# A change to a kernel

A Trainium2 kernel in raw Bass. Each change is traced through the code before it is run; then its result is given, and at the end why.

## The inputs

From the reference program:

~~~python
D_MODEL = 1024
BATCH = 1
SEQ = 4096
DEPTH = 2
N_MIXERS = 2
N_SSM_LAYERS = (DEPTH + 1) // 2
N_CONV_LAYERS = DEPTH // 2
SSM_WIDTH = D_MODEL
SSM_GROUP = 16
SSM_GROUPS = SSM_WIDTH // SSM_GROUP
SSM_STATE = 64
SSM_CHUNK = 128
DT_MIN = 0.001
DT_MAX = 0.1
CONV_WIDTH = D_MODEL
CONV_K = 3
N_GROUPS = 4
EXPERTS_PER_GROUP = 8
N_EXPERTS = N_GROUPS * EXPERTS_PER_GROUP
TOP_K = 2
D_EXPERT = D_MODEL // 2
RMS_EPS = 1e-6
kernel_name = 'hybrid_s5_shortconv_hier_moe'
_drawn_inputs = setup_inputs
def setup_inputs(seed: int = 0) -> dict:
    f32 = jnp.float32
    key = jax.random.key(seed)
    ks = jax.random.split(key, 32)
    def nrm(k, shape, scale):
        return jax.random.normal(k, shape, f32) * scale
    n_idx = jnp.arange(SSM_STATE, dtype=f32)
    ssm_shape = (N_SSM_LAYERS, SSM_GROUPS, SSM_STATE)
    return {
        'x': nrm(ks[0], (BATCH, SEQ, D_MODEL), 1.0),
        'c': nrm(ks[1], (BATCH, D_MODEL), 1.0),
        'ada_w': nrm(ks[2], (DEPTH, D_MODEL, 6 * D_MODEL), 0.1 * D_MODEL ** -0.5),
        'ada_b': nrm(ks[3], (DEPTH, 6 * D_MODEL), 0.02),
        'norm1_g': 1.0 + nrm(ks[4], (DEPTH, D_MODEL), 0.02),
        'norm2_g': 1.0 + nrm(ks[5], (DEPTH, D_MODEL), 0.02),
        'ssm_w_in': nrm(ks[6], (N_SSM_LAYERS, D_MODEL, SSM_WIDTH), D_MODEL ** -0.5),
        'ssm_lam_re': -0.5 + nrm(ks[7], ssm_shape, 0.01),
        'ssm_lam_im': math.pi * n_idx + nrm(ks[8], ssm_shape, 0.01),
        'ssm_log_dt': jax.random.uniform(ks[9], (N_SSM_LAYERS, SSM_GROUPS), f32,
                                         math.log(DT_MIN), math.log(DT_MAX)),
        'ssm_b_re': nrm(ks[10], (N_SSM_LAYERS, SSM_GROUPS, SSM_STATE, SSM_GROUP), (2 * SSM_GROUP) ** -0.5),
        'ssm_b_im': nrm(ks[11], (N_SSM_LAYERS, SSM_GROUPS, SSM_STATE, SSM_GROUP), (2 * SSM_GROUP) ** -0.5),
        'ssm_c_re': nrm(ks[12], (N_SSM_LAYERS, SSM_GROUPS, SSM_GROUP, SSM_STATE), SSM_STATE ** -0.5),
        'ssm_c_im': nrm(ks[13], (N_SSM_LAYERS, SSM_GROUPS, SSM_GROUP, SSM_STATE), SSM_STATE ** -0.5),
        'ssm_d': nrm(ks[14], (N_SSM_LAYERS, SSM_WIDTH), 1.0),
        'ssm_w_glu': nrm(ks[15], (N_SSM_LAYERS, SSM_WIDTH, 2 * D_MODEL), SSM_WIDTH ** -0.5),
        'conv_w_in': nrm(ks[16], (N_CONV_LAYERS, D_MODEL, 3 * CONV_WIDTH), D_MODEL ** -0.5),
        'conv_w': nrm(ks[17], (N_CONV_LAYERS, CONV_K, CONV_WIDTH), CONV_K ** -0.5),
        'conv_w_out': nrm(ks[18], (N_CONV_LAYERS, CONV_WIDTH, D_MODEL), CONV_WIDTH ** -0.5),
        'moe_wg': nrm(ks[19], (DEPTH, D_MODEL, N_GROUPS), D_MODEL ** -0.5),
        'moe_bg': nrm(ks[20], (DEPTH, N_GROUPS), 0.01),
        'moe_we': nrm(ks[21], (DEPTH, D_MODEL, N_EXPERTS), D_MODEL ** -0.5),
        'moe_be': nrm(ks[22], (DEPTH, N_EXPERTS), 0.01),
        'moe_w1': nrm(ks[23], (DEPTH, N_EXPERTS, D_MODEL, D_EXPERT), D_MODEL ** -0.5),
        'moe_w3': nrm(ks[24], (DEPTH, N_EXPERTS, D_MODEL, D_EXPERT), D_MODEL ** -0.5),
        'moe_w2': nrm(ks[25], (DEPTH, N_EXPERTS, D_EXPERT, D_MODEL), D_EXPERT ** -0.5),
        'final_g': 1.0 + nrm(ks[26], (D_MODEL,), 0.02),
    }
def setup_inputs(seed=0):
    import zlib
    import numpy as np
    out = dict(_drawn_inputs(seed))
    spreads = {}
    factors = {}
    for name, (base, spread) in spreads.items():
        noise = np.random.default_rng([zlib.crc32(name.encode()), seed]).standard_normal(out[name].shape)
        drawn = base * np.exp(spread * noise) if base else spread * noise
        out[name] = __import__('jax').numpy.asarray(drawn.astype(out[name].dtype))
    for name, factor in factors.items():
        out[name] = (out[name] * factor).astype(out[name].dtype)
    return out
~~~

## The kernel

This version passes the check below. Parts that the changes do not touch are left out, as marked.

~~~python
from contextlib import ExitStack
import numpy as np
import concourse.bass as bass
from concourse import mybir
F32 = mybir.dt.float32
F32R = mybir.dt.float32r
I32 = mybir.dt.int32
ALU = mybir.AluOpType
ACT = mybir.ActivationFunctionType
AX = mybir.AxisListType
P = 128
D = 1024
KD = D // P
T = 4096
NT = T // P
HALF = 512
L = T // P
G, S, CH = 64, 64, 16
# ... lines 19 to 22 left out
NG, EG, NE = 4, 8, 32
# ... lines 24 to 36 left out
    def __init__(self, eng, sem, base=0):
        self.eng, self.sem, self.base, self.n = eng, sem, base, 0
# ... lines 39 to 55 left out
    def sem(self, name, n=None):
        if n is None:
            return self.nc.alloc_semaphore(name)
        return [self.nc.alloc_semaphore(f"{name}{i}") for i in range(n)]
# ... lines 60 to 175 left out
def ssm_front(core, ident, x, norm_g, w_in, lam_re, lam_im, log_dt, b_re, b_im, c_re, c_im, d_skip, tab, u_stage, u_halves, u_dram, rot_dram, cond,
# ... lines 177 to 181 left out
    BLK, QUARTERS, LANES = 4, 4, 32
    FINE, COARSE = 8, L * 4 // 8
    x_view = x.rearrange("b (c t) d -> t c (b d)", t=L)
    u_view = u_dram.rearrange("g c (n f) -> n c g f", f=BLK * CH)
    ada_view = ada_w[0].rearrange("(k p) n -> k p n", p=P)
    SUMS_FROM, SUMS_OVER, LAST = 9, 21, NT // BLK - 1
# ... lines 188 to 199 left out
    hn_ready = core.sem("a_hn_ready", 2)
# ... lines 201 to 204 left out
    with ExitStack() as ctx:
# ... lines 206 to 210 left out
        hn, hn_at = zip(*(core.sb_at(ctx, f"a_hn{s}", [P, D]) for s in range(2)))
# ... lines 212 to 220 left out
        spin, square, norm_of = core.sb(ctx, "t_turn", [P, 2, G]), core.sb(ctx, "t_square", [P, 2, G]), core.sb(ctx, "t_norm", [P, G])
# ... lines 222 to 253 left out
        def _(sp):
# ... lines 255 to 261 left out
            sp.dma_start(dt_b[:], log_dt.broadcast_to([P, G])).then_inc(t_ld, 16)
            for k in range(KD):
                sp.dma_start(ada[k][:].rearrange("p q n -> p (q n)"), ada_view[k][:, 0:2 * D]).then_inc(m_ld[k], 16)
                if k == 5:
                    for s in range(2):
                        sp.dma_start(xb[s][:], x_view[s]).then_inc(x_ld[s], 16)
            for q in range(KD):
                sp.dma_start(piece(w_raw, q), piece(w_in[0].rearrange("(k p) n -> p k n", p=P), q)).then_inc(w_ld[q], 16)
            def load(i, s):
                sp.wait_ge(hn_ready[s], i)
                sp.dma_start(xb[s][:], x_view[2 * i + s]).then_inc(x_ld[s], 16)
# ... lines 273 to 357 left out
        def _(dve):
# ... lines 359 to 435 left out
            def shifted(s):
                dve.tensor_tensor(hn[s][:], hn[s][:], shift[:], ALU.add).then_inc(hn_ready[s], 1)
# ... lines 438 to 501 left out
        def _(pe):
# ... lines 503 to 531 left out
            def transposes(i, s):
                pe.wait_ge(hn_ready[s], i + 1)
# ... lines 534 to 556 left out
        def _(act):
# ... lines 558 to 628 left out
            for k in range(2):
                act.wait_ge(blk_stored[k], 16 * ((LAST + 1 - k) // 2))
def ssm_scan(core, ident, tab, u_stage, u_halves, u_dram, rot_dram, y_dram, k_dram, partial, mod_dram):
# ... lines 632 to 644 left out
    g_swapped, x_step, before = core.sem("s_g_swapped"), core.sem("s_before_step"), core.sem("s_before_ready")
# ... lines 646 to 650 left out
    with ExitStack() as ctx:
# ... lines 652 to 720 left out
        def _(pool):
            def term_p(i, s):
                for g in range(BG):
# ... lines 724 to 726 left out
                    pool.tensor_tensor(t2p[g][:], tab.b2[:, gs, :].broadcast_to([P, L, CH]),
                                       tab.pi[:, gs, 0:L].squeeze(1).unsqueeze(2).broadcast_to([P, L, CH]), ALU.mult) \
                        .then_inc(p_term, 1)
            def term_o(i, s):
                for g in range(BG):
# ... lines 732 to 734 left out
                    pool.tensor_tensor(t2o[g][:], tab.c2[:, gs, :].broadcast_to([P, L + 1, CH]),
                                       tab.pi[:, gs, :].squeeze(1).unsqueeze(2).broadcast_to([P, L + 1, CH]), ALU.mult) \
# ... lines 737 to 753 left out
        def _(dve):
# ... lines 755 to 758 left out
            def table_p(i, s, gs):
                for g in gs:
                    n = number(i, s, g)
                    dve.wait_ge(p_psum, n + 1)
                    dve.tensor_tensor(pt[g][:], tab.b1[:, bass.ds(n, 1), :].broadcast_to([P, L, CH]),
                                      tab.pr[:, bass.ds(n, 1), 0:L].squeeze(1).unsqueeze(2).broadcast_to([P, L, CH]), ALU.mult) \
# ... lines 765 to 770 left out
            def table_o(i, s, gs):
                for g in gs:
                    n = number(i, s, g)
                    dve.wait_ge(y_psum, n + 1)
                    dve.tensor_tensor(O[s][g][:], tab.c1[:, bass.ds(n, 1), :].broadcast_to([P, L + 1, CH]),
                                      tab.pr[:, bass.ds(n, 1), :].squeeze(1).unsqueeze(2).broadcast_to([P, L + 1, CH]), ALU.mult) \
# ... lines 777 to 790 left out
            def unwound(i, s):
# ... lines 792 to 800 left out
                for g in range(BG):
                    n = number(i, s, g)
                    dve.tensor_tensor_scan(g_[:, g, :], tab.rad[:, bass.ds(n, 1)].broadcast_to([P, P]), w[:, g, :], 0.0,
# ... lines 804 to 813 left out
            def prepare(i, s, first, more):
# ... lines 815 to 819 left out
                elif more:
# ... lines 821 to 826 left out
                if more:
# ... lines 828 to 839 left out
        def _(act):
# ... lines 841 to 896 left out
            def body(i, first, last):
                for s in range(2):
                    more = not (last and s == 1)
                    ii, ss = at(i, s, 1)
                    before_this = at(i, s, -1)
                    if more:
# ... lines 903 to 905 left out
                    if more:
# ... lines 907 to 916 left out
                    if more:
# ... lines 918 to 930 left out
        def _(pe):
# ... lines 932 to 998 left out
            def body(i, first, last):
                for s in range(2):
                    more = not (last and s == 1)
                    ii, ss = at(i, s, 1)
                    if more:
# ... lines 1004 to 1019 left out
class Routes:
    B = 4
    BATCHES = [(t, 4) for t in range(0, NT - 4, 4)] + [(NT - 4, 2), (NT - 2, 2)]
    def __init__(self, core, ctx):
        self.record = core.sbs(ctx, "route_record", 2, [P, 2 * self.B, RECORD])
        self.place = core.sbs(ctx, "route_place", 2, [P, 2 * self.B], I32)
        self.place_f = core.sb(ctx, "route_place_f", [P, 2 * self.B])
        self.columns = lambda b: [k * self.B + j for k in range(2) for j in range(self.BATCHES[b][1])]
        self.token, self.base = core.sb(ctx, "route_token", [P, 2, self.B]), core.sb(ctx, "route_base", [P, NE])
# ... lines 1029 to 1032 left out
def project(core, ident, tag, layer, src, w, x_view, norm_g, wg, bg, we, be, mod_dram, x1_dram, hn_dram, routes, slots_dram,
            later, clear):
    nc = core.nc
    sem = lambda name, n=None: core.sem(f"{tag}_{name}", n)
# ... lines 1037 to 1042 left out
    var, std, hn_ready = sem("var"), sem("std"), sem("hn_ready", 2)
    ht_psum, ht_out, lg_psum, lg_out = sem("hT_in_psum"), sem("hT_out"), sem("logits_in_psum"), sem("logits_out")
    lt_psum, lt_out, sel_set = sem("logitsT_in_psum"), sem("logitsT_out"), sem("selector")
    BT = routes.B
    r_set, r_step, r_mask, r_psum, r_out = (sem(f"route_{n}") for n in ("set", "step", "mask", "in_psum", "read"))
    r_rec, r_st = sem("route_records"), sem("route_records_stored", 2)
    CLEARS, LAST = NE * T // (64 * P), len(routes.BATCHES) - 1
    records_of = lambda b: 16 * sum(len(routes.columns(c)) for c in range(b % 2, b + 1, 2))
    pad_st = sem("pad_stored")
    with ExitStack() as ctx:
# ... lines 1053 to 1060 left out
        xb, hn = sbs("x", 2, [P, D]), sbs("hn", 2, [P, D])
# ... lines 1062 to 1075 left out
        before = room.take("before", [P, BT, NE])
# ... lines 1077 to 1087 left out
        def constants_of(eng):
            eng.dma_start(gate1[:], row(mod_dram[layer:layer + 1, :], G1 * D, D)).then_inc(const_ld, 16)
            eng.dma_start(gain[:], row(norm_g[layer:layer + 1, :], 0, D)).then_inc(const_ld, 16)
            load_mod(eng, mod_dram, layer, SC2, hn[0][:], const_ld)
# ... lines 1092 to 1097 left out
        x1_view = x1_dram[0:T, :].rearrange("(n p) d -> n p d", p=P)
        hn_view = hn_dram.rearrange("(n p) d -> n p d", p=P)
        tile_of = lambda view, i, s: view[bass.ds(2 * i + s, 1)].squeeze(0)
        @block.sync
        def _(sp):
# ... lines 1103 to 1105 left out
            def load_x(i, s):
                sp.dma_start(xb[s][:], tile_of(x_view, i, s)).then_inc(x_ld[s], 16)
            def store(i, s):
                sp.wait_ge(x1_ready[s], i + 1)
                sp.dma_start(tile_of(x1_view, i, s), xb[s][:]).then_inc(x1_st[s], 16)
                sp.wait_ge(hn_ready[s], i + 1)
                sp.dma_start(tile_of(hn_view, i, s), hn[s][:]).then_inc(hn_st[s], 16)
# ... lines 1113 to 1138 left out
        def _(pool):
# ... lines 1140 to 1146 left out
            def records(b):
                pool.wait_ge(r_rec, b + 1)
                for j in routes.columns(b):
                    pool.indirect_dma_start(slots_dram, bass.IndirectOffsetOnAxis(ap=routes.place[b % 2][:, j:j + 1], axis=0),
                                            routes.record[b % 2][:, j, :], None).then_inc(r_st[b % 2], 16)
# ... lines 1152 to 1162 left out
            for b, (first, end) in enumerate(((0, 5), (5, 8), (8, 11))):
                sums.run(pool, first, end)
                records(b)
            sums.run(pool, 11, sums.chunks)
            sums.finish(pool)
            for b in range(3, LAST):
                records(b)
            for b in (LAST - 2, LAST - 1):
                pool.wait_ge(r_st[b % 2], records_of(b))
        @block.vector
        def _(dve):
# ... lines 1174 to 1177 left out
            def finish(i, s):
# ... lines 1179 to 1196 left out
                c(dve.scalar_tensor_tensor(out=hn[s][:], in0=xb[s][:], scalar=stat[s][:, 3:4], in1=gain[:],
                                           op0=ALU.mult, op1=ALU.mult))
                dve.tensor_tensor(hn[s][:], hn[s][:], shift[:], ALU.add).then_inc(hn_ready[s], 1)
# ... lines 1200 to 1205 left out
            def first_of(c, m, values, best, n, out):
                t_, io = tmp[:, 0:m, 0:n], io32[:, NE - n:].unsqueeze(1).broadcast_to([P, m, n])
                c(dve.tensor_tensor(t_, values, best.broadcast_to([P, m, n]), ALU.not_equal))
                c(dve.scalar_tensor_tensor(out=t_, in0=t_, scalar=float(NE), in1=io, op0=ALU.mult, op1=ALU.add))
                c(dve.tensor_reduce(t2[:, 0:m, :], t_, AX.X, ALU.min))
                c(dve.tensor_tensor(out, io, t2[:, 0:m, :].broadcast_to([P, m, n]), ALU.is_equal))
            chosen = Chain(dve, r_step)
            def choose(b):
                c, tt, red = chosen, dve.tensor_tensor, dve.tensor_reduce
                t0, m = routes.BATCHES[b]
                bc = lambda a, n: a.broadcast_to([P, m, n])
# ... lines 1217 to 1225 left out
                c(tt(tmp[:, 0:m, :].rearrange("p t (g e) -> p t g e", g=NG), here[:, :, NG:].rearrange("p t (g e) -> p t g e", g=NG),
                     g_.unsqueeze(3).broadcast_to([P, m, NG, EG]), ALU.mult))
                c(red(e_.unsqueeze(3), tmp[:, 0:m, :].rearrange("p t (g e) -> p t e g", g=NG), AX.X, ALU.add))
# ... lines 1229 to 1233 left out
                for k in range(2):
                    c(tt(OH[k][:, 0:m, :].rearrange("p t (g e) -> p t g e", g=NG), g_.unsqueeze(3).broadcast_to([P, m, NG, EG]),
                         k_[k].unsqueeze(2).broadcast_to([P, m, NG, EG]), ALU.mult))
# ... lines 1237 to 1245 left out
                c(dve.tensor_scalar(rec[:, :, 0:1], routes.token[:].rearrange("p k t -> p (k t)").unsqueeze(2), float(t0 * P), None, ALU.add))
            def place(b):
# ... lines 1248 to 1250 left out
                c(tt(tmp[:, 0:m, :], ranks(m), routes.base[:].unsqueeze(1).broadcast_to([P, m, NE]), ALU.add))
                dve.sem_inc(r_out, 1)
                for k in range(2):
                    c(tt(OH[k][:, 0:m, :], OH[k][:, 0:m, :], tmp[:, 0:m, :], ALU.mult))
                    c(red(routes.place_f[:, k * BT:k * BT + m].unsqueeze(2), OH[k][:, 0:m, :], AX.X, ALU.add))
# ... lines 1256 to 1269 left out
            fold_scale(dve, c, gain[:], hn[0][:])
            c(dve.tensor_scalar(gate1[:], gate1[:], 1.0, None, ALU.add))
            def body(i, first, last):
                for s in range(2):
                    if not (last and s == 1):
                        low(*at(i, s, 1))
                    if not first:
# ... lines 1277 to 1280 left out
                        if done == NT - 2:
                            choose(LAST - 1)
# ... lines 1283 to 1287 left out
            place(LAST - 1)
            out_logits(NT // 2 - 1, 1)
            choose(LAST)
            place(LAST)
# ... lines 1292 to 1343 left out
        def _(pe):
# ... lines 1345 to 1352 left out
            def products(i, s, between=None):
# ... lines 1354 to 1357 left out
                def rest():
                    if between is not None:
# ... lines 1360 to 1362 left out
                for place, b in enumerate(order):
                    if b == 0:
                        pe.wait_ge(out_read, n + 1)
                    for k in range(KD):
                        if (place, k) == (1, 0) and between is not None:
# ... lines 1368 to 1376 left out
            def turned_hn(i, s):
                n = 2 * i + s
                pe.wait_ge(hn_ready[s], i + 1)
# ... lines 1380 to 1383 left out
                if n == NT - 1:
                    pe.wait_ge(r_out, LAST)
                for k in range(KD):
                    last = pe.transpose(pH[:, k, :], hn[s][:, k * P:(k + 1) * P], ident[:])
# ... lines 1388 to 1418 left out
            batch_ranks(LAST - 1)
# ... lines 1420 to 1422 left out
            batch_ranks(LAST)
def project_out(core, ident, tag, layer, src, wt, x_view, norm_g, wg, bg, we, be, mod_dram, x1_dram, hn_dram, routes, slots_dram,
                ahead, ahead_at):
    nc = core.nc
    sem = lambda name, n=None: core.sem(f"{tag}_{name}", n)
    seven = Seven()
    PAIRS, BANKS = NT // 2, 4
# ... lines 1430 to 1436 stand in the diff
    lt_psum, lt_out, sel_set = sem("logitsT_in_psum"), sem("logitsT_out"), sem("selector")
    BT = routes.B
    r_set, r_step, r_mask, r_psum, r_out = (sem(f"route_{n}") for n in ("set", "step", "mask", "in_psum", "read"))
    r_rec, r_st = sem("route_records"), sem("route_records_stored", 2)
    LAST = len(routes.BATCHES) - 1
    records_of = lambda b: 16 * sum(len(routes.columns(c)) for c in range(b % 2, b + 1, 2))
    ODD_ROW, EVEN_ROW = (0, 1, 2, 3, 6), (4, 5)
    with ExitStack() as ctx:
# ... lines 1445 to 1451 left out
        sum1, sum2, kept, u2 = ahead.sum1, ahead.sum2, ahead.kept, ahead.u2
        u3 = sb("u3", [P, HALF])
        gain, shift = sb("gain", [P, D]), sb("shift", [P, D])
        wr, br = sb("router", [P, KD, NL]), sb("router_bias", [P, NL])
        xo, xe, hn = sbs("x_odd", 2, [P, D]), sb("x_even", [P, D]), sbs("hn", 2, [P, D])
# ... lines 1457 to 1467 left out
        before = room.take("before", [P, BT, NE])
# ... lines 1469 to 1473 left out
        x1_view = x1_dram[0:T, :].rearrange("(n p) d -> n p d", p=P)
        hn_view = hn_dram.rearrange("(n p) d -> n p d", p=P)
        def chosen_at(p):
            return (p - 3) // 2 if p >= 3 and p % 2 == 1 else None
        def placed_at(p):
            return LAST - 2 if p == PAIRS - 1 else (p - 4) // 2 if p >= 4 and p % 2 == 0 else None
# ... lines 1480 to 1487 left out
        @block.sync
        def _(sp):
            def odd_rows(p):
                sp.dma_start(odd[p % 2][:], src_view[2 * p + 1]).then_inc(odd_ld[p % 2], 16)
# ... lines 1492 to 1505 stand in the diff
            sp.dma_start(wr[:, :, 0:NG], wg[layer].rearrange("(k p) n -> p k n", p=P)).then_inc(const_ld, 16)
            sp.dma_start(wr[:, :, NG:], we[layer].rearrange("(k p) n -> p k n", p=P)).then_inc(const_ld, 16)
            sp.dma_start(br[:, 0:NG], row(bg[layer:layer + 1, :], 0, NG)).then_inc(const_ld, 16)
# ... lines 1509 to 1537 stand in the diff
                sp.wait_ge(done, 16 * PAIRS)
        @block.gpsimd
        def _(pool):
            c = Chain(pool, r_set)
            c(pool.memset(ones[:], 1.0))
            c(pool.affine_select(out=upper[:], in_=ones[:], compare_op=ALU.is_gt, fill=0.0, base=0,
                                 pattern=[[1, P]], channel_multiplier=-1))
            c(pool.iota(io_i[:], pattern=[[1, NE]], base=0, channel_multiplier=0))
            c(pool.memset(routes.total[:], 0.0))
            c(pool.iota(tok_i[:], pattern=[[0, 2], [P, BT]], base=1, channel_multiplier=1))
            def records(b):
                pool.wait_ge(r_rec, b + 1)
# ... lines 1550 to 1557 stand in the diff
        def _(dve):
            tt = dve.tensor_tensor
            c = Chain(dve, step)
            flat = lambda a: a.rearrange("p k f -> p (k f)")
# ... lines 1562 to 1564 left out
            def first_of(c, m, values, best, n, out):
                t_, io = tmp[:, 0:m, 0:n], io32[:, NE - n:].unsqueeze(1).broadcast_to([P, m, n])
                c(dve.tensor_tensor(t_, values, best.broadcast_to([P, m, n]), ALU.not_equal))
                c(dve.scalar_tensor_tensor(out=t_, in0=t_, scalar=float(NE), in1=io, op0=ALU.mult, op1=ALU.add))
                c(dve.tensor_reduce(t2[:, 0:m, :], t_, AX.X, ALU.min))
                c(dve.tensor_tensor(out, io, t2[:, 0:m, :].broadcast_to([P, m, n]), ALU.is_equal))
            chosen = Chain(dve, r_step)
            def choose(b):
                c, tt, red = chosen, dve.tensor_tensor, dve.tensor_reduce
                t0, m = routes.BATCHES[b]
                bc = lambda a, n: a.broadcast_to([P, m, n])
# ... lines 1576 to 1584 left out
                c(tt(tmp[:, 0:m, :].rearrange("p t (g e) -> p t g e", g=NG), here[:, :, NG:].rearrange("p t (g e) -> p t g e", g=NG),
                     g_.unsqueeze(3).broadcast_to([P, m, NG, EG]), ALU.mult))
                c(red(e_.unsqueeze(3), tmp[:, 0:m, :].rearrange("p t (g e) -> p t e g", g=NG), AX.X, ALU.add))
                c(red(m1_, e_, AX.X, ALU.max))
                first_of(c, m, e_, m1_, EG, k_[0])
            def settle(b):
# ... lines 1591 to 1597 left out
                for k in range(2):
                    c(tt(OH[k][:, 0:m, :].rearrange("p t (g e) -> p t g e", g=NG), g_.unsqueeze(3).broadcast_to([P, m, NG, EG]),
                         k_[k].unsqueeze(2).broadcast_to([P, m, NG, EG]), ALU.mult))
# ... lines 1601 to 1609 left out
                c(dve.tensor_scalar(rec[:, :, 0:1], routes.token[:].rearrange("p k t -> p (k t)").unsqueeze(2), float(t0 * P), None, ALU.add))
            def place(b):
# ... lines 1612 to 1614 left out
                c(tt(tmp[:, 0:m, :], ranks(m), routes.base[:].unsqueeze(1).broadcast_to([P, m, NE]), ALU.add))
                dve.sem_inc(r_out, 1)
                for k in range(2):
                    c(tt(OH[k][:, 0:m, :], OH[k][:, 0:m, :], tmp[:, 0:m, :], ALU.mult))
                    c(red(routes.place_f[:, k * BT:k * BT + m].unsqueeze(2), OH[k][:, 0:m, :], AX.X, ALU.add))
                c(dve.tensor_copy(routes.place[b % 2][:], routes.place_f[:]))
                dve.sem_inc(r_rec, 1)
            def left_sums(p, which):
# ... lines 1623 to 1627 left out
                elif which == 2:
# ... lines 1629 to 1631 left out
                elif which == 3:
# ... lines 1633 to 1646 left out
            def from_bank(p, r, out, other):
                m = 7 * p + r
                dve.wait_ge(prod, m + 1)
                return tt(out, bank[m % BANKS][:], other, ALU.add).then_inc(read, 1)
            def normed(p, s):
                n, x = 2 * p + s, xo[p % 2] if s else xe
                dve.wait_ge(std, n + 1)
                dve.reciprocal(stat[s][:, 2:3], stat[s][:, 1:2]).then_inc(recips, 1)
                dve.wait_ge(recips, n + 1)
                c(dve.scalar_tensor_tensor(out=hn[s][:], in0=x[:], scalar=stat[s][:, 2:3], in1=gain[:], op0=ALU.mult, op1=ALU.mult))
# ... lines 1657 to 1679 stand in the diff
                        left_sums(q, 2)
                    if p >= 2:
                        out_logits(2 * (p - 2) + 1)
                elif s == 3:
                    from_bank(p, 2, u2[:], kept[:])
                    if more:
                        low(q, 2)
                    if chosen_at(p) is not None:
                        choose(chosen_at(p))
                    elif placed_at(p) is not None:
                        settle(placed_at(p))
                elif s == 4:
# ... lines 1692 to 1716 stand in the diff
                        place(placed_at(p))
                    if more:
# ... lines 1719 to 1725 stand in the diff
            dve.sem_inc(left_lo, 1)
            dve.memset(eps[:], EPS).then_inc(eps_set, 1)
            left_sums(0, 3)
            low(0, 3)
# ... lines 1730 to 1747 left out
            fold_scale(dve, c, gain[:], hn[0][:])
            slot(0, 6)
            for p in range(1, PAIRS):
                for s in range(SEVEN):
                    slot(p, s)
            normed(PAIRS - 1, 0)
            odd_done(PAIRS - 1)
            normed(PAIRS - 1, 1)
            out_logits(2 * (PAIRS - 2) + 1)
            choose(LAST - 1)
            settle(LAST - 1)
            out_logits(2 * (PAIRS - 1))
            place(LAST - 1)
            out_logits(2 * (PAIRS - 1) + 1)
            choose(LAST)
            settle(LAST)
            place(LAST)
        @block.scalar
        def _(act):
            def high(p, r):
                if r in (0, 1):
                    act.wait_ge(odd_ld[p % 2], 16 * (p // 2) + (16 if p % 2 else 0))
                elif r == 4:
# ... lines 1771 to 1775 left out
                act.activation(hi[r][:], source(p, r), ACT.Copy).then_inc(left_hi, 1)
            def w_high(r):
                if r == 5:
                    act.wait_ge(w_ld, 16)
# ... lines 1780 to 1786 stand in the diff
                act.activation(hn[s][:], x[:], ACT.Square, accum_out=stat[s][:, 0:1]).then_inc(squares, 1)
                act.wait_ge(squares, n + 1)
                act.activation(stat[s][:, 1:2], stat[s][:, 0:1], ACT.Sqrt, scale=1.0 / D, bias=eps[:, 0:1]).then_inc(std, 1)
            def keep(p):
# ... lines 1791 to 1794 left out
                act.activation(kept[:], bank[m % BANKS][:], ACT.Copy).then_inc(kept_out, 1)
# ... lines 1796 to 1800 left out
                act.activation(lT[0:64 + NL, :], pH[0:64 + NL, 1, :], ACT.Copy).then_inc(lt_out, 1)
            def slot(p, s):
                q, more = p + 1, p + 1 < PAIRS
                if s == 0 and p:
# ... lines 1805 to 1823 stand in the diff
            high(0, 4)
            w_high(4)
            high(0, 5)
            high(0, 6)
            slot(0, 1)
            w_high(5)
            w_high(6)
            for s in range(2, SEVEN):
                slot(0, s)
# ... lines 1833 to 1838 stand in the diff
            for n in range(NT - 2, NT):
                out_h(n)
                out_lT(n)
        @block.tensor
        def _(pe):
# ... lines 1844 to 1861 left out
            def turned_hn(n):
                pe.wait_ge(hn_ready, n + 1)
                if n:
                    pe.wait_ge(lg_out, n)
                if n % 2 and n < NT - 1 and placed_at((n + 1) // 2) is not None:
                    pe.wait_ge(r_out, placed_at((n + 1) // 2) + 1)
                if n == NT - 1:
                    pe.wait_ge(r_out, LAST)
                for k in range(KD):
                    last = pe.transpose(pH[:, k, :], hn[n % 2][:, k * P:(k + 1) * P], ident[:])
# ... lines 1872 to 1889 left out
            for p in range(PAIRS):
                for r in range(SEVEN):
# ... lines 1892 to 1900 left out
                    if p and r == 5:
                        router_sum(2 * (p - 1))
                        if placed_at(p) is not None:
                            batch_ranks(placed_at(p))
# ... lines 1905 to 1911 left out
            batch_ranks(LAST - 1)
# ... lines 1913 to 1915 left out
            batch_ranks(LAST)
def moe(core, ident, tag, layer, routes, slots_dram, table, w1, w3, w2, mod_dram, hn_dram, x1_dram, partial=None, next_w=None,
        final=None):
    nc = core.nc
    sem = lambda name, n=None: core.sem(f"{tag}_{name}", n)
    W13Q, PARTS = KD // 2, MOD // HALF
    ZS, LASTS = TILES + 3, routes.columns(-1)
    LAST = (len(routes.BATCHES) - 1) % 2
    setup, step, to_dve = sem("setup"), sem("dve_step"), sem("from_act")
    counted, slots_ready = sem("counted"), sem("slots_ready")
# ... lines 1926 to 1936 left out
    if partial is not None:
        p_ld, p_mm, p_out, p_st = sem("part_loaded"), sem("part_sum"), sem("part_out"), sem("part_stored")
    if next_w is not None:
# ... lines 1940 to 1942 left out
    if final is not None:
# ... lines 1944 to 1948 left out
    with ExitStack() as ctx:
# ... lines 1950 to 1964 left out
        if final is not None:
# ... lines 1966 to 1981 left out
        both, exps, g4 = room.take("both", [P, 2, ZS]), room.take("exps", [P, 2, ZS]), room.take("g4", [P, NG, ZS])
# ... lines 1983 to 1985 left out
        if partial is not None:
# ... lines 1987 to 1997 left out
        of = lambda view, e: view[bass.ds(e, 1)].squeeze(0)
# ... lines 1999 to 2005 left out
        def _(sp):
# ... lines 2007 to 2012 left out
            if partial is not None:
# ... lines 2014 to 2037 left out
            if next_w is not None:
# ... lines 2039 to 2041 left out
            if final is not None:
# ... lines 2043 to 2051 left out
        def _(pool):
# ... lines 2053 to 2056 left out
            if partial is not None:
                c(pool.memset(choice[:], 0.0))
                c(pool.memset(choice[:, PARTS - 1:PARTS], 1.0))
            for j in LASTS:
                pool.indirect_dma_start(slots_dram, bass.IndirectOffsetOnAxis(ap=routes.place[LAST][:, j:j + 1], axis=0),
                                        routes.record[LAST][:, j, :], None).then_inc(rec_st, 16)
# ... lines 2063 to 2067 left out
            def gather(t, prior):
                if prior is not None:
# ... lines 2070 to 2077 left out
                pool.indirect_dma_start(xg[:], None, hn_dram,
                                        bass.IndirectOffsetOnAxis(ap=(first_idx if prior is None else gx)[:, 0:1], axis=0)) \
# ... lines 2080 to 2094 left out
            if final is None:
# ... lines 2096 to 2122 left out
        def _(pe):
# ... lines 2124 to 2126 left out
            if partial is not None:
# ... lines 2128 to 2143 left out
            def a_part(t, e, s, ks):
                for k in ks:
                    if k % 4 == 0:
                        pe.wait_ge(xt_lo, 2 * t + k // 4 + 1)
                    if k % 2 == 0 and e is not None:
# ... lines 2149 to 2168 left out
            def out_part(t, e):
                for n in range(2):
                    pe.wait_ge(w2_lo, 4 * e + 2 * n + 2)
                    pe.wait_ge(o_out, 2 * t + n + 1)
                    for k in range(KF):
                        if n == 0 and k % 2 == 0:
                            pe.wait_ge(ht_hi, 2 * t + k // 2 + 1)
                        for w in (w2_low, w2_high):
                            pe.matmul(pO[:, n, :], hT_hi[:, k, :], w[:, n, k, :], start=k == 0 and w is w2_low, stop=False)
# ... lines 2178 to 2213 left out
        def _(act):
# ... lines 2215 to 2258 left out
            if partial is not None:
# ... lines 2260 to 2266 left out
            act.activation(exps[:], both[:], ACT.Exp).then_inc(to_dve, 1)
# ... lines 2268 to 2272 left out
            if partial is not None:
# ... lines 2274 to 2291 left out
            def square(j, src):
                act.activation(junk[:], src[:], ACT.Square, accum_out=stat[:, j, 0:1]).then_inc(squares, 1)
                act.wait_ge(squares, j + 1)
                act.activation(stat[:, j, 1:2], stat[:, j, 0:1], ACT.Sqrt, scale=1.0 / D, bias=eps[:, 0:1]).then_inc(std, 1)
            def square_rows(n, j):
                act.wait_ge(f_ld[n % FB], 16 * (n // FB) + 16)
                square(j, fb[n % FB])
            def square_late(i, j):
                act.wait_ge(late_sum, 2 * i + 2)
                square(j, late[i])
            if final is not None:
# ... lines 2303 to 2306 left out
            if final is not None:
# ... lines 2308 to 2315 left out
            if next_w is not None:
# ... lines 2317 to 2320 left out
        def _(dve):
# ... lines 2322 to 2324 left out
            if final is not None:
# ... lines 2326 to 2338 left out
            if final is not None:
# ... lines 2340 to 2352 left out
            if final is not None:
# ... lines 2354 to 2363 left out
            c(ts(both[:, 0, :], lead, -1.0, 0.0, ALU.mult, ALU.min))
            c(ts(both[:, 1, :], lead, 0.0, None, ALU.min))
            c(tt(both[:, 1, :], both[:, 0, :], both[:, 1, :], ALU.min))
# ... lines 2367 to 2371 left out
            c(red(den[:].unsqueeze(2), g4[:].rearrange("p g z -> p z g"), AX.X, ALU.add))
# ... lines 2373 to 2404 left out
            def out(t, n):
# ... lines 2406 to 2408 left out
                tile_ = nc.s_assert_within(t, 0, TILES - 1, skip_runtime_bounds_check_because="no choice of experts "
                                           "fills more than TILES tiles")
# ... lines 2411 to 2452 left out
            def late_out(t, i):
# ... lines 2454 to 2458 left out
                for n in range(2):
                    dve.wait_ge(o_psum, 2 * t + n + 3)
                    tile_ = nc.s_assert_within(t, 0, TILES - 1, skip_runtime_bounds_check_because="no choice of experts "
                                               "fills more than TILES tiles")
# ... lines 2463 to 2467 left out
            def normed(j, dst):
                dve.wait_ge(std, j + 1)
                dve.reciprocal(stat[:, j, 2:3], stat[:, j, 1:2]).then_inc(recips, 1)
                dve.wait_ge(recips, j + 1)
                return dve.scalar_tensor_tensor(out=dst[:], in0=dst[:], scalar=stat[:, j, 2:3], in1=gain[:],
                                                op0=ALU.mult, op1=ALU.mult)
            def norm_rows(n, j):
                normed(j, fb[n % FB]).then_inc(f_ready, 1)
            def norm_late(i, j):
                normed(j, late[i]).then_inc(late_ready, 1)
            t0, rest = first_tile(dve, NE - 1), more_tiles(dve, NE - 1 if final is None else NE + 1)
            for q in range(4):
                w2_split(NE - 1, q)
            if final is None:
# ... lines 2482 to 2512 left out
            if next_w is not None:
# ... lines 2514 to 2522 left out
    READ = {1: 0, 2: 3, 3: 6, 4: 9, 5: 12, 6: 18}
# ... lines 2524 to 2546 left out
class Ahead:
    def __init__(self, nc, at_byte):
        kb = lambda name, k, shape, dt=F32: nc.alloc_sbuf_tensor_at(f"ahead_{name}", shape, dt, offset=at_byte + 1024 * k)
        both = lambda name, k, shape, n: (kb(f"{name}_raw{n}", k, shape), kb(f"{name}_lo{n}", k, shape, F32R),
                                          kb(f"{name}_hi{n}", k + 4 * int(np.prod(shape[1:])) // 1024, shape, F32R))
        self.w_raw, self.w_lo, self.w_hi = zip(*(both("w", 48 + 16 * r, [P, KH, HALF], r) for r in range(SEVEN)))
        self.left_raw, self.left_lo, self.left_hi = zip(*(both("left", k, [P, KH, P], r) for r, k in enumerate((16, 20, 0, 28, 40, 32, 36))))
        self.src_odd, self.src_even, self.src_odd2 = (kb(f"src{n}", k, [P, KD, P]) for n, k in enumerate((12, 4, 24)))
        self.sum1, self.sum2, self.kept, self.u2 = (kb(f"sum{n}", k, [P, HALF]) for n, k in enumerate((8, 10, 44, 46)))
        self.size = 160
def conv_in(core, ident, tag, x_dram, norm_g, mod_row, w_in, conv_w, xr_dram, ws_dram, z_dram, w_next, gate_row, wt_dram, ahead, next_at, first_w):
# ... lines 2558 to 2560 left out
    TB, TPB = T // HALF, HALF // P
    GROUPS = 3 * MC
    RING, TILES_ = 4, 3
    KBYTES = 1024
    seven = Seven()
    OPS, COPIES, READS = seven.ops, seven.COPIES, seven.READS
# ... lines 2567 to 2569 left out
    sem = lambda name, n=None: core.sem(f"{tag}_{name}", n)
# ... lines 2571 to 2586 left out
    with ExitStack() as ctx:
# ... lines 2588 to 2617 left out
        kept = [[nc.alloc_sbuf_tensor_at(f"{tag}_kept{q}_{j}", [P, HALF], F32, offset=mix_at + KBYTES * (at_kb + 2 * j))
# ... lines 2619 to 2630 left out
        x_view = x_dram[0:T, :].rearrange("(n p) d -> n p d", p=P)
# ... lines 2632 to 2641 left out
        def _(sp):
# ... lines 2643 to 2662 left out
            for j in range(2 * TPB):
                sp.dma_start(rows[j][:], x_view[j]).then_inc(n_ld[j], 16)
            for b in range(TB):
# ... lines 2666 to 2669 left out
                if b + 2 < TB:
                    sp.wait_ge(t_psum, KD * (b + 1))
                    for j in range(TPB):
                        s = TPB * (b % 2) + j
                        sp.dma_start(rows[s][:], x_view[TPB * (b + 2) + j]).then_inc(n_ld[s], 16)
# ... lines 2675 to 2689 left out
            for n in range(OPS):
                more = n + RING < OPS
# ... lines 2692 to 2718 left out
        def _(act):
# ... lines 2720 to 2748 left out
            def keep(n, i):
# ... lines 2750 to 2755 left out
                act.activation(kept[0][JS[i]][:], bank(n, JS[i])[:], ACT.Copy).then_inc(copied, 1)
# ... lines 2757 to 2883 left out
        def _(pool):
# ... lines 2885 to 2945 left out
            def turn_fetch(i):
# ... lines 2947 to 2954 left out
                if kk == 0:
                    pool.dma_start(gate_piece[:], gate_view[q].broadcast_to([P, 2, P])).then_inc(gate_ld, 16)
# ... lines 2957 to 3014 left out
        def _(dve):
# ... lines 3016 to 3028 left out
            def filtered(q, c, t, m, zq, wait):
                tap = lambda j: taps[:, j, MC * c + m:MC * c + m + 1]
                q(dve.tensor_copy(u[1 - t][:, m, 0:2], u[t][:, m, HALF:HALF + 2]))
                if wait is not None:
# ... lines 3033 to 3069 left out
            for b in range(TB):
                q = lambda m: Chain(dve, step, base_of(0) + 1 + (b * MC + m) * per)
                more = b + 1 < TB
# ... lines 3073 to 3093 left out
            def summed(n, i, q, out):
# ... lines 3095 to 3100 left out
                dve.tensor_tensor(out[:], bank(n, JS[i])[:], kept[q][JS[i]][:], ALU.add).then_inc(read, 1)
                if r == 5:
                    dve.tensor_tensor(kept[1][JS[i]][:], bank(n, JS[i])[:], kept[1][JS[i]][:], ALU.add).then_inc(read, 1)
# ... lines 3104 to 3167 left out
def program(nc, x, c, ada_w, ada_b, norm1_g, norm2_g, ssm_w_in, ssm_lam_re, ssm_lam_im, ssm_log_dt, ssm_b_re,
            ssm_b_im, ssm_c_re, ssm_c_im, ssm_d, ssm_w_glu, conv_w_in, conv_w, conv_w_out, moe_wg, moe_bg, moe_we,
            moe_be, moe_w1, moe_w3, moe_w2, final_g, out):
    dram = lambda name, shape, dt=F32: nc.dram_tensor(name, shape, dt).ap()
# ... lines 3172 to 3174 left out
    y, hn, zT = dram("y", [T, D]), dram("hn", [T, D]), dram("zT", [D, T])
# ... lines 3176 to 3181 left out
        core = Core(nc, ctx)
# ... lines 3183 to 3229 left out
~~~

## The check

Each version is built for the chip and then run in the instruction-level simulator with its race detector on. The run must end, and the outputs must be finite and agree with the reference within bounds. A version can fail by a data race, a semaphore race, a deadlock, NaN or inf, wrong values, a read of memory that it has not written, or a refusal by the build. The simulator fills memory that was never written with NaN and refuses most reads of bytes that still belong to an earlier tile.

## Change 1, to the kernel above

~~~diff
--- before.py
+++ after.py
@@ -1430,7 +1430,8 @@
     const_ld, w_ld, w_hi_ready, w_lo_ready = sem("const_loaded"), sem("w_loaded"), sem("w_hi"), sem("w_lo")
     odd_ld, even_ld = sem("odd_loaded", 2), sem("even_loaded")
     sums, left_hi, left_lo, prod, kept_out, read, step = (sem(n) for n in ("sums", "left_hi", "left_lo", "product", "kept", "banks_read", "dve_step"))
-    xo_ld, xe_ld, xo_ready, xe_ready = sem("x_odd_loaded", 2), sem("x_even_loaded"), sem("x1_odd"), sem("x1_even")
+    xo_ld, xe_ld, xo_ready, xe_ready = sem("x_odd_loaded"), sem("x_even_loaded"), sem("x1_odd"), sem("x1_even")
+    xo_add, xe_add = sem("x_odd_added"), sem("x_even_added")
     xo_st, xe_st, ho_st, he_st = sem("x1_odd_stored", 2), sem("x1_even_stored"), sem("hn_odd_stored"), sem("hn_even_stored")
     eps_set, squares, std, recips, hn_ready = sem("eps_set"), sem("squares"), sem("std"), sem("recips"), sem("hn_ready")
     ht_psum, ht_out, lg_psum, lg_out = sem("hT_in_psum"), sem("hT_out"), sem("logits_in_psum"), sem("logits_out")
@@ -1492,14 +1493,20 @@
             def even_rows(p):
                 sp.wait_ge(left_lo, 7 * (p - 1) + 4 - 1)
                 sp.dma_start(even[:], src_view[2 * p]).then_inc(even_ld, 16)
-            def x_odd(p):
-                sp.dma_start(xo[p % 2][:], x_view[2 * p + 1]).then_inc(xo_ld[p % 2], 16)
-            def x_even(p):
-                sp.dma_start(xe[:], x_view[2 * p]).then_inc(xe_ld, 16)
+            def x1_odd(p):
+                if p < PAIRS - 1:
+                    sp.wait_ge(xo_add, 16 * p + 16)
+                else:
+                    sp.wait_ge(xo_ready, PAIRS)
+                sp.dma_start(x1_view[2 * p + 1], xo[p % 2][:]).then_inc(xo_st[p % 2], 16)
+            def x1_even(p):
+                if p < PAIRS - 1:
+                    sp.wait_ge(xe_add, 16 * p + 16)
+                else:
+                    sp.wait_ge(xe_ready, PAIRS)
+                sp.dma_start(x1_view[2 * p], xe[:]).then_inc(xe_st, 16)
             sp.dma_start(w_raw[5][:], wt[seven.XS[5]].rearrange("k p f -> p k f")).then_inc(w_ld, 16)
-            x_odd(0)
             odd_rows(1)
-            x_even(0)
             sp.dma_start(gain[:], row(norm_g[layer:layer + 1, :], 0, D)).then_inc(const_ld, 16)
             load_mod(sp, mod_dram, layer, SC2, hn[0][:], const_ld)
             load_mod(sp, mod_dram, layer, SH2, shift[:], const_ld)
@@ -1509,29 +1516,26 @@
             sp.dma_start(br[:, NG:], row(be[layer:layer + 1, :], 0, NE)).then_inc(const_ld, 16)
             even_rows(1)
             for p in range(PAIRS + 1):
-                if p:
-                    sp.wait_ge(xo_ready, p)
-                    sp.dma_start(x1_view[2 * p - 1], xo[(p - 1) % 2][:]).then_inc(xo_st[(p - 1) % 2], 16)
-                    sp.wait_ge(hn_ready, 2 * p - 1)
-                    sp.dma_start(hn_view[2 * p - 2], hn[0][:]).then_inc(he_st, 16)
-                    if p < PAIRS:
-                        sp.wait_ge(xe_st, 16 * p)
-                        x_even(p)
                 if p + 2 < PAIRS:
                     sp.wait_ge(sums, 4 * p + 4)
                     odd_rows(p + 2)
                 if p:
+                    x1_even(p - 1)
+                if p == PAIRS - 1:
+                    sp.wait_ge(xo_st[p % 2], 16 * (p // 2))
+                    sp.dma_start(xo[p % 2][:], x_view[2 * p + 1]).then_inc(xo_ld, 16)
+                if p:
+                    x1_odd(p - 1)
+                    sp.wait_ge(hn_ready, 2 * p - 1)
+                    sp.dma_start(hn_view[2 * p - 2], hn[0][:]).then_inc(he_st, 16)
+                if p == PAIRS - 1:
+                    sp.wait_ge(xe_st, 16 * p)
+                    sp.dma_start(xe[:], x_view[2 * p]).then_inc(xe_ld, 16)
+                if p:
                     sp.wait_ge(hn_ready, 2 * p)
                     sp.dma_start(hn_view[2 * p - 1], hn[1][:]).then_inc(ho_st, 16)
-                if p + 1 < PAIRS:
-                    if p:
-                        sp.wait_ge(xo_st[(p - 1) % 2], 16 * ((p - 1) // 2 + 1))
-                    x_odd(p + 1)
                 if p + 2 < PAIRS:
                     even_rows(p + 2)
-                if p < PAIRS:
-                    sp.wait_ge(xe_ready, p + 1)
-                    sp.dma_start(x1_view[2 * p], xe[:]).then_inc(xe_st, 16)
             for q in range(2):
                 sp.wait_ge(xo_st[q], 16 * PAIRS // 2)
             for done in (xe_st, he_st, ho_st):
@@ -1550,8 +1554,15 @@
                 for j in routes.columns(b):
                     pool.indirect_dma_start(slots_dram, bass.IndirectOffsetOnAxis(ap=routes.place[b % 2][:, j:j + 1], axis=0),
                                             routes.record[b % 2][:, j, :], None).then_inc(r_st[b % 2], 16)
-            for b in range(LAST):
-                records(b)
+            for p in range(PAIRS):
+                if p < PAIRS - 1:
+                    pool.wait_ge(xe_ready, p + 1)
+                    pool.dma_start(xe[:], x_view[2 * p], accum_op=ALU.add).then_inc(xe_add, 16)
+                    pool.wait_ge(xo_ready, p + 1)
+                    pool.dma_start(xo[p % 2][:], x_view[2 * p + 1], accum_op=ALU.add).then_inc(xo_add, 16)
+                if placed_at(p) is not None:
+                    records(placed_at(p))
+            records(LAST - 1)
             for b in (LAST - 2, LAST - 1):
                 pool.wait_ge(r_st[b % 2], records_of(b))
         @block.vector
@@ -1657,23 +1668,25 @@
                 tt(hn[s][:], hn[s][:], shift[:], ALU.add).then_inc(hn_ready, 1)
             A, B = slice(0, HALF), slice(HALF, D)
             def slot(p, s):
-                q, more, x = p + 1, p + 1 < PAIRS, xo[p % 2]
+                q, more, last, x = p + 1, p + 1 < PAIRS, p + 1 == PAIRS, xo[p % 2]
                 if s == 0:
                     if p:
                         left_sums(p, 4)
                         odd_done(p - 1)
-                        normed(p - 1, 0)
                         low(p, 6)
                 elif s == 1:
                     dve.wait_ge(kept_out, p + 1)
-                    dve.wait_ge(xo_ld[p % 2], 16 * (p // 2) + 16)
-                    c(tt(x[:, A], x[:, A], kept[:], ALU.add))
+                    if last:
+                        dve.wait_ge(xo_ld, 16)
+                        c(tt(x[:, A], x[:, A], kept[:], ALU.add))
+                    elif p >= 2:
+                        dve.wait_ge(xo_st[p % 2], 16 * (p // 2))
                     if more:
                         low(q, 0)
+                elif s == 2:
+                    from_bank(p, 1, x[:, A], x[:, A] if last else kept[:])
                     if p:
-                        normed(p - 1, 1)
-                elif s == 2:
-                    from_bank(p, 1, x[:, A], x[:, A])
+                        normed(p - 1, 0)
                     if more:
                         low(q, 1)
                         left_sums(q, 1)
@@ -1692,25 +1705,31 @@
                     dve.wait_ge(read, 7 * p + 2)
                     from_bank(p, 3, u3[:], u2[:])
                     dve.wait_ge(read, 7 * p + 3)
-                    dve.wait_ge(xe_ld, 16 * p + 16)
-                    both = xe[:].rearrange("p (a b) -> p a b", a=2)
-                    c(tt(both, both, u3[:].unsqueeze(1).broadcast_to([P, 2, HALF]), ALU.add))
+                    if last:
+                        dve.wait_ge(xe_ld, 16)
+                        both = xe[:].rearrange("p (a b) -> p a b", a=2)
+                        c(tt(both, both, u3[:].unsqueeze(1).broadcast_to([P, 2, HALF]), ALU.add))
+                    elif p:
+                        dve.wait_ge(xe_st, 16 * p)
+                    if p:
+                        normed(p - 1, 1)
                     if more:
                         left_sums(q, 3)
                 elif s == 5:
-                    from_bank(p, 4, xe[:, A], xe[:, A])
+                    from_bank(p, 4, xe[:, A], xe[:, A] if last else u3[:])
                     if more:
                         low(q, 3)
                         low(q, 4)
-                    if p == PAIRS - 1:
+                    if last:
                         settle(placed_at(p))
                 else:
-                    from_bank(p, 5, xe[:, B], xe[:, B])
+                    from_bank(p, 5, xe[:, B], xe[:, B] if last else u3[:])
                     dve.wait_ge(read, 7 * p + 5)
                     dve.sem_inc(xe_ready, 1)
                     from_bank(p, 5, u2[:], u2[:])
                     dve.wait_ge(read, 7 * p + 6)
-                    c(tt(x[:, B], x[:, B], u2[:], ALU.add))
+                    if last:
+                        c(tt(x[:, B], x[:, B], u2[:], ALU.add))
                     if p:
                         out_logits(2 * (p - 1))
                     if placed_at(p) is not None:
@@ -1719,7 +1738,7 @@
                         low(q, 5)
             def odd_done(p):
                 x = xo[p % 2]
-                from_bank(p, 6, x[:, B], x[:, B])
+                from_bank(p, 6, x[:, B], x[:, B] if p == PAIRS - 1 else u2[:])
                 dve.wait_ge(read, 7 * p + 7)
                 dve.sem_inc(xo_ready, 1)
             dve.sem_inc(sums, 2)
@@ -1780,7 +1799,10 @@
                 act.activation(w_hi[r][:], w_raw[r][:], ACT.Copy).then_inc(w_hi_ready, 1)
             def square(p, s):
                 n, x = 2 * p + s, xo[p % 2] if s else xe
-                act.wait_ge(xo_ready if s else xe_ready, p + 1)
+                if p < PAIRS - 1:
+                    act.wait_ge(xo_add if s else xe_add, 16 * p + 16)
+                else:
+                    act.wait_ge(xo_ready if s else xe_ready, PAIRS)
                 if p:
                     act.wait_ge(ho_st if s else he_st, 16 * p)
                     act.wait_ge(ht_psum, n - 1)
@@ -1805,19 +1827,20 @@
                     if p >= 2:
                         out_h(2 * (p - 2) + 1)
                     high(p, 6)
-                    square(p - 1, 1)
                 if s == 1:
                     keep(p)
                     if p >= 2:
                         out_lT(2 * (p - 2) + 1)
+                    if p:
+                        square(p - 1, 0)
+                if s == 3 and p:
+                    square(p - 1, 1)
                 if s == 4 and p:
                     out_h(2 * (p - 1))
                 if s == 5 and p:
                     out_lT(2 * (p - 1))
                 for r in {1: (0,), 2: (1,), 3: (2,), 5: (3, 4), 6: (5,)}.get(s, ()) if more else ():
                     high(q, r)
-                if s == 6:
-                    square(p, 0)
             act.sem_inc(left_hi, 1)
             act.wait_ge(eps_set, 1)
             high(0, 3)
@@ -1833,6 +1856,7 @@
             for p in range(1, PAIRS):
                 for s in range(SEVEN):
                     slot(p, s)
+            square(PAIRS - 1, 0)
             out_h(2 * (PAIRS - 2) + 1)
             square(PAIRS - 1, 1)
             out_lT(2 * (PAIRS - 2) + 1)
~~~

### Trace

1. The diff in order.
 - Semaphores: `xo_ld` goes from two to one; `xo_add` and `xe_add` are new.
 - SP: the per-pair loads of `xo`/`xe` go, except for pair 15. `x1_even` and `x1_odd` wait on the add semaphores, or on `xe_ready`/`xo_ready` for the last pair. The loop is reordered.
 - Pool: accumulating DMAs of `x_view` rows into `xe` and `xo[p % 2]`, interleaved with `records`.
 - DVE: `from_bank` adds `kept`, `u3`, `u2` instead of x. New waits on `xo_st`, `xe_st`. `normed(p-1,0)` moves to slot 2 and `normed(p-1,1)` to slot 4.
 - ACT: `square` waits on the adds and moves to slots 1 and 3; `square(15,0)` comes after the loop.

2. Arithmetic. PAIRS = 16. Before, odd A = x + kept + bank1, odd B = x + u2 + bank6, even halves = x + u3 + bank4 or bank5. Now DVE forms the same sums without x and the DMA adds x; pair 15 keeps the old form. Values match up to fp32 rounding order.

3. Are `u2`, `u3` and `kept` intact at their later reads? `u2` is finished by `from_bank(p, 5, u2[:], u2[:])`, and `dve.wait_ge(read, 7 * p + 6)` follows. `odd_done(p)` reads it in slot (p+1,0), and the next write is in slot (p+1,3). `u3` is written in slot 4 behind `wait_ge(read, 7 * p + 3)` and read in slots 5 and 6. `kept` is still read in slot 3 by `from_bank(p, 2, u2[:], kept[:])`, after the new slot 2 read. A guard that held for the old last read also holds for the new one. Closed.

4. Counts of `read`: banks 1, 2, 3, 4, 5, 5, 6 give 7p+1 to 7p+7. `xe_ready` rises after 7p+5 and covers both xe halves; `xo_ready` rises after 7p+7 and covers xo A and B. The Pool DMA therefore starts after completed writes.

5. Legality of the DMA: the Trainium skill page on DMA gives accumulation to GpSimd's queue only, and `pool.dma_start` is that queue. `xe` and `xo` are fp32 [128,1024], and `x_view` rows were loaded plainly into them before, so no cast appears. That page also warns that an accumulate beside another access to the same bytes loses writes, so every neighbour needs checking.

6. Accesses to `xe`. Pool adds for pair p after `xe_ready` = p+1. SP stores after `xe_add` = 16p+16. ACT's square waits on the same value. `normed(p,0)` waits on `std`, which follows that square. Next write: slot (p+1,5), after slot (p+1,4) has `wait_ge(xe_st, 16 * p)` for its own p. For p=1 that is 16, the store of pair 0. DVE's read in slot (p+1,2) is earlier on its own queue, and its result has been chained. No overlap. For pair 15, SP loads after `hn_ready` 29 (normed(14,0) done) and `xe_st` 240, which is fifteen stores. DVE then waits `xe_ld` 16.

7. Accesses to `xo`. Pair 2 waits `xo_st[0]` 16 in slot 1, the store of pair 0. A middle pair, 7, waits `xo_st[1]` 48, the stores of 1, 3 and 5. Pairs 0 and 1 have no predecessor and write A and B entirely before the accumulate. Pair 15: SP waits `xo_st[1]` 16*7 = 112, the stores of 1 through 13. Is normed(13,1), a reader of xo[1], done? SP passed `hn_ready` 28 in iteration 14, which is that norm. Closed.

8. Could one `xo_add` semaphore mix two DMAs into different buffers? DMA p+1 needs `xo_ready` p+2, raised in slot (p+2,0). By slot (p+1,4) DVE has passed `std` for odd p, behind ACT's wait on `xo_add` 16(p+1). So DMA p has landed completely before DMA p+1 is issued. For `xe_add` the `xe_st` wait gives the same order. No semaphore race there.

9. Does Pool block? Iteration 4 needs `xe_ready` 5 (slot (4,6)), `xo_ready` 5 (slot (5,0)), then records(0) needs `r_rec` 1, from place in slot (4,6). placed_at gives 0 to 5 for p = 4 to 14 and 6 for p = 15, then records(7): eight batches, as before. place(8) can need records(6) only, which follows slot (15,6). No cycle.

10. Does SP block? Iteration p: `sums` 4p+4 from slot (p,0), stores of p-1, `hn_ready` 2p-1 from slot (p,2), 2p from slot (p,4), then even_rows(p+2) on `left_lo` 7(p+1)+3 from slot (p,5). DVE slot (p,4) needs the even store, which SP makes before any `hn_ready` wait. `odd_rows` lost the waits on `xo_ready` p and `hn_ready` 2p-1. Both were formerly raised in slot (p,0) right after `left_sums(p,4)` and before `low(p,6)`, so they protected no later reader of `odd`; low(p,0) and low(p,1) are earlier on DVE.

11. ACT: square(p-1,0) in slot 1 now precedes high(q,0). It needs `xe_add` 16p from pair p-1's slot 6, `he_st` 16(p-1), `ht_psum` 2p-3, all earlier. square(p-1,1) in slot 3 needs `xo_ready` p from slot (p,0) through Pool, and `ht_psum` 2p-2, which belongs to pair p-1's rows. `std` order stays even, odd. At the end, square(15,0) precedes out_h(29); it needs `xe_ready` 16 and `he_st` 240, both reached without it.

12. PE: could the later norms stall a transpose ahead of a product that DVE needs? The loop lines placing `turned_hn` are left out. But turned_hn(2p-2) already waits `lg_out` 2p-2, raised by out_logits(2p-3) at the end of slot (p,2), after the new norm. turned_hn(2p-1) waits `lg_out` 2p-1 from slot (p,6), after slot 4. So neither stall is new for p ≥ 2; pair 1 would share the loop position.

13. Ends. SP iteration 16 waits `xe_ready` 16 and `xo_ready` 16, then `hn_ready` 31 and 32. Stores total 8 per `xo_st` and 16 for `xe_st`, matching 128 and 256. Semaphores grow by one; the total cannot be formed from the printed lines.

14. Weighing: no fault emerges. The riskiest new access is Pool's accumulate into `xe`, whose reuse is closed by `dve.wait_ge(xe_st, 16 * p)` together with the `std` chain. Remaining doubt sits in the unseen PE placement and the semaphore total. The forecast is a pass.

Verdict before the run: it passes the check (chance of passing: 87 in 100).

### Result

The version passed the check. It also gave the right result on a Trainium2 chip.

## Why change 1 passed

A near version failed with a data race:

~~~text
RaceCondition: Single-core race (core 0)
READ(cout_x_even) without proper synchronization with prior op WRITE(cout_x_even) that updates cout_x_even_loaded to 16, but this READ only waited on cout_x_even_loaded >= 0 since its last clear or decrement (499 increments before that are not counted). The prior op is SDMA packets on HWDGE queue of SP (qSPDynamicHW) engines 0,1,2,3,4,5,6,7,8,9,10,11,12,13,14,15 (#957 on engine 0).
[cut]
~~~

From that version to this one:

~~~diff
--- before.py
+++ after.py
@@ -1525,10 +1525,12 @@
                     sp.wait_ge(xo_st[p % 2], 16 * (p // 2))
                     sp.dma_start(xo[p % 2][:], x_view[2 * p + 1]).then_inc(xo_ld, 16)
-                    sp.wait_ge(xe_st, 16 * p)
-                    sp.dma_start(xe[:], x_view[2 * p]).then_inc(xe_ld, 16)
                 if p:
                     x1_odd(p - 1)
                     sp.wait_ge(hn_ready, 2 * p - 1)
                     sp.dma_start(hn_view[2 * p - 2], hn[0][:]).then_inc(he_st, 16)
+                if p == PAIRS - 1:
+                    sp.wait_ge(xe_st, 16 * p)
+                    sp.dma_start(xe[:], x_view[2 * p]).then_inc(xe_ld, 16)
+                if p:
                     sp.wait_ge(hn_ready, 2 * p)
                     sp.dma_start(hn_view[2 * p - 1], hn[1][:]).then_inc(ho_st, 16)
~~~

The riskiest point is reloading `xe` for the last pair, the only load left on `xe_ld`. Pair 14's rows in `xe` have three readers. SP's store and ACT's `square(14, 0)` both start from `xe_add` 240; DVE's `normed(14, 0)` reads after that square. `xe_st` 240 proves only that the store has finished. The passing order first runs `sp.wait_ge(hn_ready, 2 * p - 1)`, with p = 15 the value 29. `normed(14, 0)` raises that, after waiting on `std` from the square, so both readers are done before `sp.dma_start(xe[:], x_view[2 * p])`.

The near version issued that load right after `xe_st` 240, ahead of the `hn_ready` wait. The message fits: an HWDGE write from SP that takes `cout_x_even_loaded` to 16, against a READ that waited for no load. The message does not name the reader; likely it is `square(14, 0)` or `normed(14, 0)`, since neither waits on `xe_ld`. The rule, from the message and the code: a refill must be ordered after every reader, not only the store. In the earlier pairs no load refills `xe`; DVE overwrites it in slot 5, after `normed` on its own queue and `xe_st`.

The trace in hindsight. The forecast was right. Step 6 decided it: "SP loads after `hn_ready` 29 (normed(14,0) done) and `xe_st` 240"; the near run confirms the first of these is needed.

Step 3 is false in saying that `u3` is written behind `wait_ge(read, 7 * p + 3)`. The write stands behind `wait_ge(read, 7 * p + 2)` and itself raises `read` to 7p+3; that wait follows it, ahead of the reads in slots 5 and 6, so the conclusion holds.

Step 11 is false in "which belongs to pair p-1's rows": `ht_psum` 2p-2 counts rows 0 to 2p-3, taking one increment per row as `square`'s own wait implies, so it ends at pair p-2's odd row. No harm follows.

Step 10 weighs `odd` by DVE's `low` alone; the dropped `hn_ready` wait also followed ACT's `high(p, 0)` and `high(p, 1)`. For p of 2 and more the printed code still orders them: DVE's `normed(p - 2, 1)` in slot (p-1,4), ahead of `left_sums(p, 4)`, waits on `std` from `square(p - 2, 1)`, which ACT runs in slot (p-1,3), after both. For p = 1 the order rests on left-out lines such as the body of `low`. Steps 9 and 12 also lean on left-out lines of `place` and PE; the pass settles those doubts for the simulator, and the chip gave the right result.

To carry over. When a change moves a DMA refill of a shared buffer, list every engine that reads the old contents and find a wait ahead of the refill that covers each one; the store's own semaphore covers only the store where the store was issued without waiting for the other readers.
